# A change to a kernel

A Trainium2 kernel in raw Bass. Each change is traced through the code before it is run; then its result is given, and at the end why.

## The inputs

From the reference program:

~~~python
D_MODEL = 1024
BATCH = 1
SEQ = 512
DEPTH = 1
DEC_BATCH = 1
DEC_SEQ = 32
PAST_LEN = 512
CHUNK = 64
MIX_WIDTH = D_MODEL
WIDTH_A = MIX_WIDTH // 2
WIDTH_B = MIX_WIDTH - WIDTH_A
IN_COLS = 3 * WIDTH_A + 2 * WIDTH_B
CONV_A = 3
CONV_B = 31
N_KEYS = 128
N_EXPERTS = N_KEYS * N_KEYS
PEER_HEADS = 8
PEER_TOPK = 16
D_KEY = 128
PEER_BLOCK = 128
EPS = 1e-6
kernel_name = 'hymba_style_conv_hybrid_peer_stream_step'
_drawn_inputs = setup_inputs
def setup_inputs(seed: int = 0) -> dict:
    key = jax.random.key(seed)
    ks = jax.random.split(key, 20)
    f32 = jnp.float32
    def nrm(k, shape, scale):
        return jax.random.normal(k, shape, f32) * scale
    def gain(k, shape):
        return 1.0 + 0.05 * jax.random.normal(k, shape, f32)
    return {
        'x_prompt': nrm(ks[0], (BATCH, SEQ, D_MODEL), 1.0),
        'x_sample': nrm(ks[1], (DEC_BATCH, DEC_SEQ, D_MODEL), 1.0),
        'cache_conv_a': nrm(ks[2], (DEPTH, DEC_BATCH, CONV_A - 1, WIDTH_A), 1.0),
        'cache_conv_b': nrm(ks[3], (DEPTH, DEC_BATCH, CONV_B - 1, WIDTH_B), 1.0),
        'norm_mix_g': gain(ks[4], (DEPTH, D_MODEL)),
        'w_in': nrm(ks[5], (DEPTH, D_MODEL, IN_COLS), D_MODEL ** -0.5),
        'conv_a_w': nrm(ks[6], (DEPTH, CONV_A, WIDTH_A), CONV_A ** -0.5),
        'conv_b_w': nrm(ks[7], (DEPTH, CONV_B, WIDTH_B), CONV_B ** -0.5),
        'conv_b_b': nrm(ks[8], (DEPTH, WIDTH_B), 0.02),
        'conv_norm_g': gain(ks[9], (DEPTH, WIDTH_B)),
        'conv_norm_b': nrm(ks[10], (DEPTH, WIDTH_B), 0.02),
        'out_norm_a_g': gain(ks[11], (DEPTH, WIDTH_A)),
        'out_norm_b_g': gain(ks[12], (DEPTH, WIDTH_B)),
        'w_out': nrm(ks[13], (DEPTH, MIX_WIDTH, D_MODEL), MIX_WIDTH ** -0.5),
        'norm_ffn_g': gain(ks[14], (DEPTH, D_MODEL)),
        'w_q': nrm(ks[15], (DEPTH, D_MODEL, PEER_HEADS * 2 * D_KEY), D_MODEL ** -0.5),
        'sub_keys': nrm(ks[16], (DEPTH, PEER_HEADS, 2, N_KEYS, D_KEY), D_KEY ** -0.5),
        'u_experts': nrm(ks[17], (DEPTH, N_EXPERTS, D_MODEL), D_MODEL ** -0.5),
        'v_experts': nrm(ks[18], (DEPTH, N_EXPERTS, D_MODEL), PEER_HEADS ** -0.5),
        'final_norm_g': gain(ks[19], (D_MODEL,)),
    }
def setup_inputs(seed=0):
    import zlib
    import numpy as np
    out = dict(_drawn_inputs(seed))
    spreads = {}
    factors = {'conv_norm_b': 3.316}
    for name, (base, spread) in spreads.items():
        noise = np.random.default_rng([zlib.crc32(name.encode()), seed]).standard_normal(out[name].shape)
        drawn = base * np.exp(spread * noise) if base else spread * noise
        out[name] = __import__('jax').numpy.asarray(drawn.astype(out[name].dtype))
    for name, factor in factors.items():
        out[name] = (out[name] * factor).astype(out[name].dtype)
    return out
~~~

## The kernel

This version passes the check below. Parts that the changes do not touch are left out, as marked.

~~~python
from contextlib import ExitStack
import concourse.bass as bass
from concourse import mybir
F32 = mybir.dt.float32
F32R = mybir.dt.float32r
U32 = mybir.dt.uint32
I32 = mybir.dt.int32
F16 = mybir.dt.float16
ALU = mybir.AluOpType
ACT = mybir.ActivationFunctionType
AX_X = mybir.AxisListType.X
P = 128
D = 1024
KC = D // P
T_PROMPT, T_SAMPLE = 512, 32
T = T_PROMPT + T_SAMPLE
HALF = T // 2
WIDTH = 512
WC = WIDTH // P
TAPS_A, TAPS_B = 3, 31
HIST_A, HIST_B = TAPS_A - 1, TAPS_B - 1
PAD_A = 2 * HIST_A + T
PAD_B = 2 * HIST_B + T
HEADS, TOPK, NKEYS = 8, 16, 128
TILES = (T + P - 1) // P
EPS = 1e-6
RING = 4
N_IN, N_OUT, N_Q = 5 * WC, KC, 2 * HEADS
N_U = NKEYS
GROUP = 8
GROUPS = NKEYS // GROUP
N_V = GROUPS * KC
FIRST_OUT = N_IN
FIRST_Q = FIRST_OUT + N_OUT
FIRST_U = FIRST_Q + N_Q
FIRST_V = FIRST_U + N_U
N_UNITS = FIRST_V + N_V
GATE_UP = 2.0 ** 14
GT = 32
GTS = T // GT
BATCH = 4
BATCHES = GT // BATCH
U_BEFORE = 10
U_AFTER = N_U // RING - U_BEFORE - GTS
PARAMS = {}
N_PARAMS = 0
# ... lines 47 to 51 left out
CACHE_A = WC * 2 * HIST_A
N_CACHE = CACHE_A + WC * 2 * HIST_B
def build(nc, stream, x_t, params, sub_keys, y_t, caches):
    gates_dram = nc.dram_tensor("gates_dram", (GTS, P, NKEYS, GT), F32, kind="Internal").ap()
    acts_dram = nc.dram_tensor("acts_dram", (N_U, P, T), F32, kind="Internal").ap()
    with ExitStack() as ctx:
        def sb_in(stack, name, shape, dt=F32):
            return stack.enter_context(nc.sbuf_tensor(name, shape, dt))
        def sb(name, shape, dt=F32):
            return sb_in(ctx, name, shape, dt)
        def sem(name):
            return ctx.enter_context(nc.semaphore(name))
        par = sb("par", [P, N_PARAMS])
        hid = sb("hid", [P, KC, T])
        mov_hi = sb("mov_hi", [P, KC, T], F32R)
        mov_lo = sb("mov_lo", [P, KC, T], F32R)
        raw = sb("raw", [P, RING, KC * P])
        w_hi = sb("w_hi", [P, RING, KC * P], F32R)
        w_lo = sb("w_lo", [P, RING, KC * P], F32R)
# ... lines 71 to 75 left out
        std = sb("std", [P, T])
        rstd = sb("rstd", [P, T])
        cache_out = sb("cache_out", [P, N_CACHE])
        mixer = ExitStack()
        proj = sb_in(mixer, "proj", [P, N_IN, T])
# ... lines 81 to 83 left out
        nrm = sb_in(mixer, "nrm", [P, KC, T])
        sq = sb_in(mixer, "sq", [P, KC, T])
# ... lines 86 to 125 left out
        final = ExitStack()
        sq_f = sb_in(final, "sq_f", [P, KC, T])
        y_sb = sb_in(final, "y_sb", [P, KC, T])
        final.close()
        ps_unit = ctx.enter_context(nc.psum_tensor("ps_unit", [P, 4, 512], F32))
        ps_misc = ctx.enter_context(nc.psum_tensor("ps_misc", [P, 4, 512], F32))
        params_in = sem("params_in")
        x_in = sem("x_in")
        keys_in = sem("keys_in")
        raw_in = [sem(f"raw_in{s}") for s in range(RING)]
        hi_made = sem("hi_made")
        lo_made = sem("lo_made")
        unit_done = sem("unit_done")
        act_took = sem("act_took")
        dve_took = sem("dve_took")
        consts_made = sem("consts_made")
        iota_made = sem("iota_made")
        ident_made = sem("ident_made")
        sq_made = sem("sq_made")
        sum_done = sem("sum_done")
        std_made = sem("std_made")
        nrm_made = sem("nrm_made")
        mov_hi_made = sem("mov_hi_made")
        mov_lo_made = sem("mov_lo_made")
        conv_b_made = sem("conv_b_made")
        ya_made = sem("ya_made")
        centred = sem("centred")
        scaled_b = sem("scaled_b")
        silu_made = sem("silu_made")
# ... lines 155 to 175 left out
        def par_col(name, i, n=1):
            return par[:, PARAMS[name] + i:PARAMS[name] + i + n]
        def halves(ap):
            return ap.rearrange("p (a b) -> p a b", a=2)
        def unit_psum(j):
            return ps_unit[:, 2 * (j % 2):2 * (j % 2) + 2, 0:HALF]
        def sum_psum(pair_of_banks):
            return ps_misc[:, 2 * pair_of_banks:2 * pair_of_banks + 2, 0:HALF]
        @block.sync
        def _(sp):
            def load(lap, j):
                if not (isinstance(lap, int) and lap == 0):
                    sp.wait_ge(hi_made, RING * (lap - 1) + j + 1)
                    sp.wait_ge(lo_made, RING * (lap - 1) + j + 1)
                src = stream[bass.ds(RING * lap + j, 1)].rearrange("a p n -> p (a n)")
                sp.dma_start(raw[:, j, :], src).then_inc(raw_in[j], 16)
            def load_acts(half, q):
                for n in (2 * q, 2 * q + 1):
                    sp.wait_ge(act_saved[n], 16 * (half + 1))
                acts = acts_dram[bass.ds(4 * half + 2 * q, 2)].rearrange("e p t -> p e t")
                sp.dma_start(acts_in[:, q], acts).then_inc(acts_back[q], 16)
            def load_gates(pair_lap, s):
                g = gates_dram[:, :, bass.ds(4 * (2 * pair_lap + s), 4), :].rearrange("g p e t -> p g (e t)")
                sp.dma_start(gates_in[:, s].rearrange("p g e t -> p g (e t)"), g).then_inc(gates_back[s], 16)
            sp.dma_start(hid[:], x_t).then_inc(x_in, 16)
            sp.dma_start(par[:], params).then_inc(params_in, 16)
            for j in range(RING):
                load(0, j)
            with sp.Fori(1, FIRST_V // RING - 4) as lap:
                for j in range(RING):
                    load(lap, j)
            sp.wait_ge(g_saved[0], 16 * ((GTS + 1) // 2))
            sp.wait_ge(g_saved[1], 16 * (GTS // 2))
            for s in range(2):
                load_gates(0, s)
                load_acts(0, s)
            with sp.Fori(FIRST_V // RING - 4, FIRST_V // RING) as lap:
                for j in range(RING):
                    load(lap, j)
            sp.wait_ge(prod_made, 2)
            load_acts(1, 0)
            def value_lap(pair_lap, s, gates_too=True):
                v = 8 * pair_lap + 4 * s
                sp.wait_ge(prod_made, v + 4)
                if gates_too:
                    load_gates(pair_lap + 1, s)
                load_acts(2 * pair_lap + s + 1, 1)
                for j in range(RING):
                    if j == 2 and gates_too:
                        sp.wait_ge(prod_made, v + 6)
                        load_acts(2 * pair_lap + s + 2, 0)
                    load(2 * pair_lap + s + FIRST_V // RING, j)
            with sp.Fori(0, GROUPS - 1) as pair_lap:
                value_lap(pair_lap, 0)
                value_lap(pair_lap, 1)
            value_lap(GROUPS - 1, 0, gates_too=False)
            for j in range(RING):
                load(N_UNITS // RING - 1, j)
            sp.wait_ge(y_saved, 16 * KC)
            sp.wait_ge(cache_saved, 16)
        @block.gpsimd
        def _(pool):
            nc.gpsimd.memset(ones[:], 1.0).then_inc(consts_made, 1)
            nc.gpsimd.memset(eps[:], EPS).then_inc(consts_made, 1)
            nc.gpsimd.iota(iota_i[:], [[1, P]], base=0, channel_multiplier=0).then_inc(iota_made, 1)
            nc.gpsimd.memset(ident[:], 0.0).then_inc(ident_made, 1)
            pool.wait_ge(ident_made, 1)
            nc.gpsimd.affine_select(out=ident[:], in_=ident[:], compare_op=ALU.not_equal, fill=1.0, base=0,
                                    pattern=[[-1, P]], channel_multiplier=1).then_inc(ident_made, 1)
            def split_low(lap, j):
                pool.wait_ge(raw_in[j], 16 * (lap + 1))
                pool.wait_ge(hi_made, RING * lap + j + 1)
                if not (isinstance(lap, int) and lap == 0):
                    pool.wait_ge(unit_done, RING * (lap - 1) + j + 1)
                nc.gpsimd.tensor_tensor(w_lo[:, j, :], raw[:, j, :], w_hi[:, j, :].bitcast(F32),
                                        ALU.subtract).then_inc(lo_made, 1)
            for j in range(RING):
                split_low(0, j)
            with pool.Fori(1, N_UNITS // RING) as lap:
                for j in range(RING):
                    split_low(lap, j)
        @block.tensor
        def _(pe):
            def unit(lap, j, hi, lo):
                u = RING * lap + j
                pe.wait_ge(hi_made, u + 1)
                pe.wait_ge(lo_made, u + 1)
                out = unit_psum(j)
                for k in range(KC):
                    for n, (w, m) in enumerate(((w_hi, hi), (w_hi, lo), (w_lo, hi))):
                        for a in range(2):
                            last = nc.tensor.matmul(out[:, a, :], w[:, j, k * P:(k + 1) * P],
                                                    m[:, k, a * HALF:(a + 1) * HALF],
                                                    start=(k == 0 and n == 0), stop=(k == KC - 1 and n == 2))
                last.then_inc(unit_done, 1)
            def channel_sum(src, chunks, to):
                for k in range(chunks):
                    for a in range(2):
                        last = nc.tensor.matmul(sum_psum(to)[:, a, :], ones[:], src(k)[:, a * HALF:(a + 1) * HALF],
                                                start=(k == 0), stop=(k == chunks - 1))
                last.then_inc(sum_done, 1)
            pe.wait_ge(consts_made, 2)
            pe.wait_ge(sq_made, KC)
            channel_sum(lambda k: sq[:, k], KC, 0)
            pe.wait_ge(mov_hi_made, KC)
            pe.wait_ge(mov_lo_made, KC)
            for j in range(RING):
                if j >= 2:
                    pe.wait_ge(act_took, j - 1)
                unit(0, j, mov_hi, mov_lo)
            with pe.Fori(1, N_IN // RING) as lap:
                for j in range(RING):
                    pe.wait_ge(act_took, RING * lap + j - 1)
                    unit(lap, j, mov_hi, mov_lo)
            pe.wait_ge(conv_b_made, WC)
            channel_sum(lambda c: proj[:, 2 * c], WC, 0)
            pe.wait_ge(sq_made, KC + WC)
            channel_sum(lambda c: sq[:, WC + c], WC, 1)
            pe.wait_ge(std_made, 2)
            pe.wait_ge(sq_made, KC + 2 * WC)
            channel_sum(lambda c: sq[:, c], WC, 1)
            pe.wait_ge(sq_made, KC + 3 * WC)
            channel_sum(lambda c: sq[:, c], WC, 0)
            pe.wait_ge(mov_hi_made, 2 * KC)
            pe.wait_ge(mov_lo_made, 2 * KC)
            pe.wait_ge(act_took, N_IN)
            for n in range(N_OUT):
                if n >= 2:
                    pe.wait_ge(dve_took, n - 1)
                unit(FIRST_OUT // RING + n // RING, n % RING, mov_hi, mov_lo)
            pe.wait_ge(sq_made, 2 * KC + 3 * WC)
            channel_sum(lambda k: sq[:, k], KC, 0)
            pe.wait_ge(mov_hi_made, 3 * KC)
            pe.wait_ge(mov_lo_made, 3 * KC)
            pe.wait_ge(dve_took, N_OUT)
            pe.wait_ge(keys_in, 16)
            def head_scores(head, s):
                pe.wait_ge(act_took, N_IN + 2 * head + 2)
                if not (isinstance(head, int) and head == 0):
                    pe.wait_ge(scores_took, head)
                for t in range(TILES):
                    n = min(P, T - t * P)
                    for side in range(2):
                        last = nc.tensor.matmul(ps_misc[0:n, t // 2, (t % 2) * 256 + side * P:(t % 2) * 256 + side * P + P],
                                                q_ring[:, 2 * s + side, t * P:t * P + n],
                                                key_view(head, s, side), start=True, stop=True)
                last.then_inc(scores_done, 1)
            def key_view(head, s, side):
                return keys[:, bass.ds(2 * head + side, 1), :].rearrange("p a n -> p (a n)")
# ... lines 325 to 338 left out
            def u_unit(lap, j):
                pe.wait_ge(act_took, N_IN + N_Q + RING * lap + j - 1)
                unit(FIRST_U // RING + lap, j, mov_hi, mov_lo)
# ... lines 342 to 360 left out
            def gate_batch(tg, b):
                n = BATCHES * tg + b
                pe.wait_ge(hot_made, n + 1)
                if not (isinstance(tg, int) and tg == 0 and b < 4):
                    pe.wait_ge(g_took, n - 3)
                for x in range(BATCH):
                    for m, g in enumerate((gated_hi, gated_lo)):
                        last = nc.tensor.matmul(ps_misc[:, b % 4, x * P:(x + 1) * P], hot_j[:, b % 2, x],
                                                g[:, b % 2, x], start=(m == 0), stop=(m == 1))
                last.then_inc(g_done, 1)
            def gate_group(tg):
                for j in range(RING):
                    gate_batch(tg, 2 * j)
                    gate_batch(tg, 2 * j + 1)
                    u_unit(tg + U_BEFORE, j)
# ... lines 376 to 378 left out
            with pe.Fori(N_U // RING - U_AFTER, N_U // RING) as lap:
                for j in range(RING):
                    u_unit(lap, j)
            def value_group(pair_lap, s):
                g = 2 * pair_lap + s
                pe.wait_ge(prod_made, GROUP * (g + 1))
                for n in range(KC):
                    first = isinstance(pair_lap, int) and pair_lap == 0 and s == 0 and n < 2
                    if not first:
                        pe.wait_ge(dve_took, N_OUT + KC * g + n - 1)
                    unit(FIRST_V // RING + 2 * g + n // RING, n % RING, prod_hi[:, s], prod_lo[:, s])
            pe.wait_ge(act_took, N_IN + N_Q + N_U)
            value_group(0, 0)
            value_group(0, 1)
            with pe.Fori(1, GROUPS // 2) as pair_lap:
                value_group(pair_lap, 0)
                value_group(pair_lap, 1)
            pe.wait_ge(sq_made, 3 * KC + 3 * WC)
            channel_sum(lambda k: sq_f[:, k], KC, 0)
        @block.scalar
        def _(act):
            def split_high(lap, j):
                lap, j = lap + j // RING, j % RING
                act.wait_ge(raw_in[j], 16 * (lap + 1))
                if not (isinstance(lap, int) and lap == 0):
                    act.wait_ge(unit_done, RING * (lap - 1) + j + 1)
                nc.scalar.activation(w_hi[:, j, :], raw[:, j, :], ACT.Copy).then_inc(hi_made, 1)
            def take(lap, j, out, func=ACT.Copy):
                act.wait_ge(unit_done, RING * lap + j + 1)
                nc.scalar.activation(halves(out), unit_psum(j), func).then_inc(act_took, 1)
            def root(n, to, scale):
                act.wait_ge(sum_done, n)
                nc.scalar.activation(halves(std[:]), sum_psum(to), ACT.Sqrt, bias=eps[:], scale=scale).then_inc(std_made, 1)
            def mov_high(n0, chunks):
                for n, k in enumerate(chunks):
                    act.wait_ge(nrm_made, n0 + n + 1)
                    nc.scalar.activation(mov_hi[:, k], nrm[:, k], ACT.Copy).then_inc(mov_hi_made, 1)
            act.wait_ge(x_in, 16)
            act.wait_ge(consts_made, 2)
            for k in range(KC):
                nc.scalar.activation(sq[:, k], hid[:, k], ACT.Square).then_inc(sq_made, 1)
            split_high(0, 0)
            split_high(0, 1)
            root(1, 0, 1.0 / D)
            mov_high(0, range(KC))
            def mix_unit(lap, j, func):
                split_high(lap, j + 2)
                out = proj[:, bass.ds(RING * lap + j, 1)].rearrange("p a t -> p (a t)")
                take(lap, j, out, func)
# ... lines 428 to 430 left out
            with act.Fori(2 * WC // RING, N_IN // RING) as lap:
                for j in range(RING):
                    mix_unit(lap, j, ACT.Copy)
            for c in range(WC):
                act.wait_ge(ya_made, c + 1)
                nc.scalar.activation(sq[:, WC + c], proj[:, 2 * WC + 3 * c], ACT.Square).then_inc(sq_made, 1)
            root(3, 1, 1.0 / WIDTH)
            mov_high(KC, range(WC))
            act.wait_ge(cache_made, 1)
            act.dma_start(caches, cache_out[:]).then_inc(cache_saved, 16)
            for c in range(WC):
                act.wait_ge(centred, c + 1)
                nc.scalar.activation(sq[:, c], proj[:, 2 * c], ACT.Square).then_inc(sq_made, 1)
            root(4, 1, 1.0 / WIDTH)
            for c in range(WC):
                act.wait_ge(scaled_b, c + 1)
                nc.scalar.activation(proj[:, 2 * c + 1], proj[:, 2 * c], ACT.Silu, bias=par_col("conv_norm_b", c),
                                     scale=par_col("conv_norm_g", c)).then_inc(silu_made, 1)
            for c in range(WC):
                act.wait_ge(silu_made, c + 1)
                nc.scalar.activation(sq[:, c], proj[:, 2 * c + 1], ACT.Square).then_inc(sq_made, 1)
            root(5, 0, 1.0 / WIDTH)
            mov_high(KC + WC, range(WC, KC))
            for n in range(N_OUT):
                split_high(FIRST_OUT // RING, n + 2)
                act.wait_ge(dve_took, n + 1)
                nc.scalar.activation(sq[:, n], hid[:, n], ACT.Square).then_inc(sq_made, 1)
            root(6, 0, 1.0 / D)
            mov_high(2 * KC, range(KC))
            def take_scores(head):
                act.wait_ge(scores_done, head + 1)
                for b in range(2):
                    nc.scalar.activation(
                        scores[:, bass.ds(head, 1), 2 * b:2 * b + 2, :].rearrange("p a t n -> p (a t n)"),
                        ps_misc[:, b, :], ACT.Copy)
                nc.scalar.activation(
                    scores[0:T_SAMPLE, bass.ds(head, 1), TILES - 1, :].rearrange("p a n -> p (a n)"),
                    ps_misc[0:T_SAMPLE, 2, 0:2 * NKEYS], ACT.Copy).then_inc(scores_took, 1)
            def q_unit(lap, j):
                split_high(FIRST_Q // RING + lap, j + 2)
                take(FIRST_Q // RING + lap, j, q_ring[:, j])
# ... lines 472 to 484 left out
            def spill(lap, j):
                act.wait_ge(act_took, N_IN + N_Q + RING * lap + j + 1)
                dst = acts_dram[bass.ds(RING * lap + j, 1)].rearrange("a p t -> p (a t)")
                act.dma_start(dst, act_ring[:, j % 2]).then_inc(act_saved[j], 16)
            def u_unit(lap, j, first=False, between=None):
                split_high(FIRST_U // RING + lap, j + 2)
                if not first:
                    act.wait_ge(act_saved[(j + 2) % RING], 16 * (lap + j // 2))
                if between:
                    between()
                take(FIRST_U // RING + lap, j, act_ring[:, j % 2], ACT.Gelu)
                spill(lap, j)
# ... lines 497 to 511 left out
            def take_gates(tg, s, b):
                act.wait_ge(g_done, BATCHES * tg + b + 1)
                nc.scalar.activation(gates[:, s, :, BATCH * b:BATCH * (b + 1)].rearrange("p i t -> p t i"),
                                     ps_misc[:, b % 4, :].rearrange("p (t i) -> p t i", t=BATCH),
                                     ACT.Copy, scale=1.0 / GATE_UP).then_inc(g_took, 1)
            def gate_group(tg, s, first):
                for j in range(RING):
                    def between():
                        if j == 0 and not first:
                            act.wait_ge(g_saved[s], 8 * (tg - s))
                        take_gates(tg, s, 2 * j)
                        take_gates(tg, s, 2 * j + 1)
                    u_unit(U_BEFORE + tg, j, between=between)
                act.wait_ge(g_took, BATCHES * (tg + 1))
                dst = gates_dram[bass.ds(tg, 1)].rearrange("a p i t -> p (a i t)")
                act.dma_start(dst, gates[:, s].rearrange("p i t -> p (i t)")).then_inc(g_saved[s], 16)
# ... lines 528 to 536 left out
            with act.Fori(FIRST_V // RING, N_UNITS // RING - 1) as lap:
                for j in range(RING):
                    split_high(lap, j + 2)
            for j in range(2):
                split_high(N_UNITS // RING - 1, j + 2)
            for n in range(KC):
                act.wait_ge(dve_took, N_OUT + N_V - KC + n + 1)
                nc.scalar.activation(sq_f[:, n], hid[:, n], ACT.Square).then_inc(sq_made, 1)
            root(7, 0, 1.0 / D)
            for k in range(KC):
# ... lines 547 to 549 left out
        def _(dve):
            count = {"n": 0, "loop": 0}
            def step(ins):
                ins.then_inc(dve_step, 1)
                count["n"] += 1
            def settle():
                dve.wait_ge(dve_step, count["n"] + count["loop"])
            def settle_for_max():
                settle()
                dve.sem_inc(dve_step, 1)
                count["n"] += 1
            def norm_chunks(n_std, src, gains, chunks):
                dve.wait_ge(std_made, n_std)
                step(nc.vector.reciprocal(rstd[:], std[:]))
                settle()
                for k in chunks:
                    nc.vector.scalar_tensor_tensor(out=nrm[:, k], in0=src(k), scalar=gains(k), in1=rstd[:],
                                                   op0=ALU.mult, op1=ALU.mult).then_inc(nrm_made, 1)
            def mov_low(n0, chunks):
                for n, k in enumerate(chunks):
                    dve.wait_ge(mov_hi_made, n0 + n + 1)
                    dve.wait_ge(nrm_made, n0 + n + 1)
                    nc.vector.tensor_tensor(mov_lo[:, k], nrm[:, k], mov_hi[:, k].bitcast(F32),
                                            ALU.subtract).then_inc(mov_lo_made, 1)
            dve.wait_ge(params_in, 16)
            nc.vector.memset(pad_a[:, :, 0:HIST_A], 0.0)
            nc.vector.memset(pad_b[:, :, 0:HIST_B], 0.0)
            nc.vector.tensor_copy(pad_a[:, :, HIST_A + T_PROMPT:2 * HIST_A + T_PROMPT],
                                  par_col("hist_a", 0, WC * HIST_A).rearrange("p (c n) -> p c n", c=WC))
            step(nc.vector.tensor_copy(pad_b[:, :, HIST_B + T_PROMPT:2 * HIST_B + T_PROMPT],
                                       par_col("hist_b", 0, WC * HIST_B).rearrange("p (c n) -> p c n", c=WC)))
            dve.wait_ge(x_in, 16)
            norm_chunks(1, lambda k: hid[:, k], lambda k: par_col("mix_g", k), range(KC))
            mov_low(0, range(KC))
            def causal_conv(pad, hist, taps, weight, bias, out, c):
                n = hist + T
                acc = conv[:, 0:n]
                if bias is None:
                    step(nc.vector.tensor_scalar(acc, pad[:, c, 0:n], weight(0), None, ALU.mult))
                else:
                    step(nc.vector.tensor_scalar(acc, pad[:, c, 0:n], weight(0), bias, ALU.mult, ALU.add))
                settle()
                for k in range(1, taps - 1):
                    step(nc.vector.scalar_tensor_tensor(out=acc, in0=pad[:, c, k:k + n], scalar=weight(k), in1=acc,
                                                        op0=ALU.mult, op1=ALU.add))
                    settle()
                for at, to, m in ((0, 0, T_PROMPT), (T_PROMPT + hist, T_PROMPT, T_SAMPLE)):
                    last = nc.vector.scalar_tensor_tensor(
                        out=out[:, to:to + m], in0=pad[:, c, at + taps - 1:at + taps - 1 + m],
                        scalar=weight(taps - 1), in1=conv[:, at:at + m], op0=ALU.mult, op1=ALU.add)
                return last
# ... lines 601 to 609 left out
            for c in range(WC):
# ... lines 611 to 616 left out
                step(causal_conv(pad_a, HIST_A, TAPS_A, lambda k: par_col("conv_a_w", c * TAPS_A + k), None, h, c))
                settle()
                nc.vector.tensor_tensor(h, h, b, ALU.mult).then_inc(ya_made, 1)
            for pad, hist, at in ((pad_a, HIST_A, 0), (pad_b, HIST_B, CACHE_A)):
                out = cache_out[:, at:at + WC * 2 * hist].rearrange("p (c s n) -> p c s n", c=WC, s=2)
                nc.vector.tensor_copy(out[:, :, 0, :], pad[:, :, T_PROMPT:T_PROMPT + hist])
                last = nc.vector.tensor_copy(out[:, :, 1, :], pad[:, :, 2 * hist + T - hist:2 * hist + T])
            last.then_inc(cache_made, 1)
            dve.wait_ge(sum_done, 2)
            mean = conv[:, 0:T]
            step(nc.vector.tensor_scalar(halves(mean), sum_psum(0), 1.0 / WIDTH, None, ALU.mult))
            settle()
            for c in range(WC):
                nc.vector.tensor_tensor(proj[:, 2 * c], proj[:, 2 * c], mean, ALU.subtract).then_inc(centred, 1)
            norm_chunks(2, lambda c: proj[:, 2 * WC + 3 * c], lambda c: par_col("out_a_g", c), range(WC))
            mov_low(KC, range(WC))
            dve.wait_ge(std_made, 3)
            step(nc.vector.reciprocal(rstd[:], std[:]))
            settle()
            dve.wait_ge(centred, WC)
            for c in range(WC):
                nc.vector.tensor_tensor(proj[:, 2 * c], proj[:, 2 * c], rstd[:], ALU.mult).then_inc(scaled_b, 1)
            dve.wait_ge(silu_made, WC)
            norm_chunks(4, lambda k: proj[:, 2 * (k - WC) + 1], lambda k: par_col("out_b_g", k - WC), range(WC, KC))
            mov_low(KC + WC, range(WC, KC))
            for n in range(N_OUT):
                dve.wait_ge(unit_done, FIRST_OUT + n + 1)
                nc.vector.tensor_tensor(halves(hid[:, n]), halves(hid[:, n]), unit_psum(n), ALU.add).then_inc(dve_took, 1)
            dve.wait_ge(dve_took, N_OUT)
            norm_chunks(5, lambda k: hid[:, k], lambda k: par_col("ffn_g", k), range(KC))
            mov_low(2 * KC, range(KC))
            dve.wait_ge(iota_made, 1)
            dve.wait_ge(mov_lo_made, 3 * KC)
            step(nc.vector.tensor_copy(iota[:], iota_i[:]))
            settle()
# ... lines 652 to 654 left out
            LOWEST = -3.0e38
            with dve.Fori(0, HEADS) as head:
                PER_HEAD = 27
# ... lines 658 to 796 left out
            def collect(pair_lap, s, n):
                g = 2 * pair_lap + s
                dve.wait_ge(unit_done, FIRST_V + KC * g + n + 1)
                nc.vector.tensor_tensor(halves(hid[:, n]), halves(hid[:, n]), unit_psum(n), ALU.add).then_inc(dve_took, 1)
# ... lines 801 to 810 left out
            for n in range(KC):
                collect(GROUPS // 2 - 1, 1, n)
            count["n"] += 2 * N_U
            dve.wait_ge(dve_took, N_OUT + N_V)
            dve.wait_ge(std_made, 6)
            step(nc.vector.reciprocal(rstd[:], std[:]))
            settle()
            for k in range(KC):
                nc.vector.scalar_tensor_tensor(out=y_sb[:, k], in0=hid[:, k], scalar=par_col("final_g", k), in1=rstd[:],
                                               op0=ALU.mult, op1=ALU.mult).then_inc(y_made, 1)
def kernel(x_prompt, x_sample, cache_conv_a, cache_conv_b, norm_mix_g, w_in, conv_a_w, conv_b_w, conv_b_b,
           conv_norm_g, conv_norm_b, out_norm_a_g, out_norm_b_g, w_out, norm_ffn_g, w_q, sub_keys, u_experts,
# ... lines 823 to 826 left out
    def columns(w):
        w = np.asarray(w).reshape(KC, P, -1, P)
        return w.transpose(2, 1, 0, 3).reshape(-1, P, KC * P)
    def per_channel(a, chunks):
        a = np.asarray(a).reshape(chunks, P, -1)
        return a.transpose(1, 0, 2).reshape(P, -1)
    w_in_units = columns(w_in[0])
    order = [n * WC + c for c in range(WC) for n in (3, 4)] + [n * WC + c for c in range(WC) for n in (0, 1, 2)]
    u = np.asarray(u_experts[0]).reshape(NKEYS, P, KC, P).transpose(0, 3, 2, 1).reshape(N_U, P, KC * P)
    v = np.asarray(v_experts[0]).reshape(GROUPS, GROUP, P, KC, P).transpose(0, 3, 2, 1, 4).reshape(N_V, P, GROUP * P)
    stream = np.concatenate([w_in_units[order], columns(w_out[0]), columns(w_q[0]), u, v])
    x = np.concatenate([np.asarray(x_prompt[0]), np.asarray(x_sample[0])])
    x_t = np.ascontiguousarray(x.reshape(T, KC, P).transpose(2, 1, 0))
    params = np.concatenate([
# ... lines 841 to 844 left out
        per_channel(np.asarray(cache_conv_a[0, 0]).T, WC), per_channel(np.asarray(cache_conv_b[0, 0]).T, WC)], axis=1)
# ... lines 846 to 848 left out
    ins = [nc.dram_tensor(name, a.shape, mybir.dt.from_np(a.dtype), kind="ExternalInput").ap()
           for name, a in arrays.items()]
    y_t = nc.dram_tensor("y_t", (P, KC, T), F32, kind="ExternalOutput").ap()
    caches = nc.dram_tensor("caches", (P, N_CACHE), F32, kind="ExternalOutput").ap()
# ... lines 853 to 855 left out
    def cache(at, hist, which):
        c = got["caches"][:, at:at + WC * 2 * hist].reshape(P, WC, 2, hist)[:, :, which]
        return np.ascontiguousarray(c.transpose(2, 1, 0).reshape(1, 1, hist, WIDTH))
# ... lines 859 to 861 left out
~~~

## The check

Each version is built for the chip and then run in the instruction-level simulator with its race detector on. The run must end, and the outputs must be finite and agree with the reference within bounds. A version can fail by a data race, a semaphore race, a deadlock, NaN or inf, wrong values, a read of memory that it has not written, or a refusal by the build. The simulator fills memory that was never written with NaN and refuses most reads of bytes that still belong to an earlier tile.

## Change 1, to the kernel above

~~~diff
--- before.py
+++ after.py
@@ -24,12 +24,14 @@
 HEADS, TOPK, NKEYS = 8, 16, 128
 TILES = (T + P - 1) // P
 EPS = 1e-6
+XQ = 4
 RING = 4
 N_IN, N_OUT, N_Q = 5 * WC, KC, 2 * HEADS
 N_U = NKEYS
 GROUP = 8
 GROUPS = NKEYS // GROUP
 N_V = GROUPS * KC
+OUTPUTS = 2 * KC
 FIRST_OUT = N_IN
 FIRST_Q = FIRST_OUT + N_OUT
 FIRST_U = FIRST_Q + N_Q
@@ -40,7 +42,7 @@
 GTS = T // GT
 BATCH = 4
 BATCHES = GT // BATCH
-U_BEFORE = 10
+U_BEFORE = 11
 U_AFTER = N_U // RING - U_BEFORE - GTS
 PARAMS = {}
 N_PARAMS = 0
@@ -130,7 +132,7 @@
         ps_unit = ctx.enter_context(nc.psum_tensor("ps_unit", [P, 4, 512], F32))
         ps_misc = ctx.enter_context(nc.psum_tensor("ps_misc", [P, 4, 512], F32))
         params_in = sem("params_in")
-        x_in = sem("x_in")
+        x_in = [sem(f"x_in{q}") for q in range(XQ)]
         keys_in = sem("keys_in")
         raw_in = [sem(f"raw_in{s}") for s in range(RING)]
         hi_made = sem("hi_made")
@@ -142,8 +144,11 @@
         iota_made = sem("iota_made")
         ident_made = sem("ident_made")
         sq_made = sem("sq_made")
+        out_half_done = sem("out_half_done")
+        hid_made = sem("hid_made")
         sum_done = sem("sum_done")
         std_made = sem("std_made")
+        rstd_made = sem("rstd_made")
         nrm_made = sem("nrm_made")
         mov_hi_made = sem("mov_hi_made")
         mov_lo_made = sem("mov_lo_made")
@@ -197,11 +202,14 @@
             def load_gates(pair_lap, s):
                 g = gates_dram[:, :, bass.ds(4 * (2 * pair_lap + s), 4), :].rearrange("g p e t -> p g (e t)")
                 sp.dma_start(gates_in[:, s].rearrange("p g e t -> p g (e t)"), g).then_inc(gates_back[s], 16)
-            sp.dma_start(hid[:], x_t).then_inc(x_in, 16)
-            sp.dma_start(par[:], params).then_inc(params_in, 16)
+            for q in range(XQ):
+                part = slice(q * KC // XQ, (q + 1) * KC // XQ)
+                sp.dma_start(hid[:, part], x_t[:, part]).then_inc(x_in[q], 16)
+                if q == 0:
+                    sp.dma_start(par[:], params).then_inc(params_in, 16)
             for j in range(RING):
                 load(0, j)
-            with sp.Fori(1, FIRST_V // RING - 4) as lap:
+            with sp.Fori(1, FIRST_V // RING - U_AFTER + 1) as lap:
                 for j in range(RING):
                     load(lap, j)
             sp.wait_ge(g_saved[0], 16 * ((GTS + 1) // 2))
@@ -209,7 +217,7 @@
             for s in range(2):
                 load_gates(0, s)
                 load_acts(0, s)
-            with sp.Fori(FIRST_V // RING - 4, FIRST_V // RING) as lap:
+            with sp.Fori(FIRST_V // RING - U_AFTER + 1, FIRST_V // RING) as lap:
                 for j in range(RING):
                     load(lap, j)
             sp.wait_ge(prod_made, 2)
@@ -268,15 +276,17 @@
                                                     m[:, k, a * HALF:(a + 1) * HALF],
                                                     start=(k == 0 and n == 0), stop=(k == KC - 1 and n == 2))
                 last.then_inc(unit_done, 1)
-            def channel_sum(src, chunks, to):
-                for k in range(chunks):
+            def channel_sum(src, ks, chunks, to, n_sq=None):
+                for k in ks:
+                    if n_sq is not None:
+                        pe.wait_ge(sq_made, n_sq + k + 1)
                     for a in range(2):
                         last = nc.tensor.matmul(sum_psum(to)[:, a, :], ones[:], src(k)[:, a * HALF:(a + 1) * HALF],
                                                 start=(k == 0), stop=(k == chunks - 1))
-                last.then_inc(sum_done, 1)
+                    if k == chunks - 1:
+                        last.then_inc(sum_done, 1)
             pe.wait_ge(consts_made, 2)
-            pe.wait_ge(sq_made, KC)
-            channel_sum(lambda k: sq[:, k], KC, 0)
+            channel_sum(lambda k: sq[:, k], range(KC), KC, 0, 0)
             pe.wait_ge(mov_hi_made, KC)
             pe.wait_ge(mov_lo_made, KC)
             for j in range(RING):
@@ -287,27 +297,48 @@
                 for j in range(RING):
                     pe.wait_ge(act_took, RING * lap + j - 1)
                     unit(lap, j, mov_hi, mov_lo)
+            def out_unit(group, n):
+                j = n % RING
+                u = FIRST_OUT + group * WC + n
+                pe.wait_ge(hi_made, u + 1)
+                pe.wait_ge(lo_made, u + 1)
+                for o in range(2):
+                    q = KC * group + 2 * n + o
+                    if q >= 2:
+                        pe.wait_ge(dve_took, q - 1)
+                    out = unit_psum(o)
+                    for k in range(WC):
+                        for m, (w, mov) in enumerate(((w_hi, mov_hi), (w_hi, mov_lo), (w_lo, mov_hi))):
+                            for a in range(2):
+                                at = (WC * o + k) * P
+                                last = nc.tensor.matmul(out[:, a, :], w[:, j, at:at + P],
+                                                        mov[:, WC * group + k, a * HALF:(a + 1) * HALF],
+                                                        start=(k == 0 and m == 0), stop=(k == WC - 1 and m == 2))
+                    last.then_inc(unit_done if o else out_half_done, 1)
             pe.wait_ge(conv_b_made, WC)
-            channel_sum(lambda c: proj[:, 2 * c], WC, 0)
-            pe.wait_ge(sq_made, KC + WC)
-            channel_sum(lambda c: sq[:, WC + c], WC, 1)
+            channel_sum(lambda c: proj[:, 2 * c], range(WC), WC, 0)
+            channel_sum(lambda c: sq[:, WC + c], range(WC), WC, 1, KC)
+            pe.wait_ge(mov_hi_made, KC + WC)
+            pe.wait_ge(mov_lo_made, KC + WC)
+            pe.wait_ge(act_took, N_IN)
+            out_unit(0, 0)
+            out_unit(0, 1)
+            pe.wait_ge(centred, WC)
+            channel_sum(lambda c: sq[:, c], range(WC), WC, 0, KC + WC)
+            out_unit(0, 2)
+            out_unit(0, 3)
             pe.wait_ge(std_made, 2)
-            pe.wait_ge(sq_made, KC + 2 * WC)
-            channel_sum(lambda c: sq[:, c], WC, 1)
-            pe.wait_ge(sq_made, KC + 3 * WC)
-            channel_sum(lambda c: sq[:, c], WC, 0)
+            channel_sum(lambda c: sq[:, c], range(WC), WC, 1, KC + 2 * WC)
             pe.wait_ge(mov_hi_made, 2 * KC)
             pe.wait_ge(mov_lo_made, 2 * KC)
-            pe.wait_ge(act_took, N_IN)
-            for n in range(N_OUT):
-                if n >= 2:
-                    pe.wait_ge(dve_took, n - 1)
-                unit(FIRST_OUT // RING + n // RING, n % RING, mov_hi, mov_lo)
-            pe.wait_ge(sq_made, 2 * KC + 3 * WC)
-            channel_sum(lambda k: sq[:, k], KC, 0)
+            for n in range(WC):
+                out_unit(1, n)
+                if n > 0:
+                    channel_sum(lambda k: sq[:, k], range(2 * n - 2, 2 * n), KC, 0, KC + 3 * WC)
+            channel_sum(lambda k: sq[:, k], range(KC - 2, KC), KC, 0, KC + 3 * WC)
             pe.wait_ge(mov_hi_made, 3 * KC)
             pe.wait_ge(mov_lo_made, 3 * KC)
-            pe.wait_ge(dve_took, N_OUT)
+            pe.wait_ge(dve_took, OUTPUTS)
             pe.wait_ge(keys_in, 16)
             def head_scores(head, s):
                 pe.wait_ge(act_took, N_IN + 2 * head + 2)
@@ -379,22 +410,25 @@
             with pe.Fori(N_U // RING - U_AFTER, N_U // RING) as lap:
                 for j in range(RING):
                     u_unit(lap, j)
-            def value_group(pair_lap, s):
+            def value_group(pair_lap, s, final=False):
                 g = 2 * pair_lap + s
                 pe.wait_ge(prod_made, GROUP * (g + 1))
                 for n in range(KC):
                     first = isinstance(pair_lap, int) and pair_lap == 0 and s == 0 and n < 2
                     if not first:
-                        pe.wait_ge(dve_took, N_OUT + KC * g + n - 1)
+                        pe.wait_ge(dve_took, OUTPUTS + KC * g + n - 1)
                     unit(FIRST_V // RING + 2 * g + n // RING, n % RING, prod_hi[:, s], prod_lo[:, s])
+                    if final and n >= 2:
+                        channel_sum(lambda k: sq_f[:, k], (n - 2,), KC, 0, 2 * KC + 3 * WC)
             pe.wait_ge(act_took, N_IN + N_Q + N_U)
             value_group(0, 0)
             value_group(0, 1)
-            with pe.Fori(1, GROUPS // 2) as pair_lap:
+            with pe.Fori(1, GROUPS // 2 - 1) as pair_lap:
                 value_group(pair_lap, 0)
                 value_group(pair_lap, 1)
-            pe.wait_ge(sq_made, 3 * KC + 3 * WC)
-            channel_sum(lambda k: sq_f[:, k], KC, 0)
+            value_group(GROUPS // 2 - 1, 0)
+            value_group(GROUPS // 2 - 1, 1, final=True)
+            channel_sum(lambda k: sq_f[:, k], range(KC - 2, KC), KC, 0, 2 * KC + 3 * WC)
         @block.scalar
         def _(act):
             def split_high(lap, j):
@@ -413,9 +447,9 @@
                 for n, k in enumerate(chunks):
                     act.wait_ge(nrm_made, n0 + n + 1)
                     nc.scalar.activation(mov_hi[:, k], nrm[:, k], ACT.Copy).then_inc(mov_hi_made, 1)
-            act.wait_ge(x_in, 16)
             act.wait_ge(consts_made, 2)
             for k in range(KC):
+                act.wait_ge(x_in[k * XQ // KC], 16)
                 nc.scalar.activation(sq[:, k], hid[:, k], ACT.Square).then_inc(sq_made, 1)
             split_high(0, 0)
             split_high(0, 1)
@@ -431,17 +465,23 @@
             with act.Fori(2 * WC // RING, N_IN // RING) as lap:
                 for j in range(RING):
                     mix_unit(lap, j, ACT.Copy)
+            first_out = FIRST_OUT // RING
+            split_high(first_out, 2)
+            split_high(first_out, 3)
             for c in range(WC):
                 act.wait_ge(ya_made, c + 1)
                 nc.scalar.activation(sq[:, WC + c], proj[:, 2 * WC + 3 * c], ACT.Square).then_inc(sq_made, 1)
+            mov_high(KC, range(WC))
             root(3, 1, 1.0 / WIDTH)
-            mov_high(KC, range(WC))
             act.wait_ge(cache_made, 1)
             act.dma_start(caches, cache_out[:]).then_inc(cache_saved, 16)
             for c in range(WC):
                 act.wait_ge(centred, c + 1)
                 nc.scalar.activation(sq[:, c], proj[:, 2 * c], ACT.Square).then_inc(sq_made, 1)
-            root(4, 1, 1.0 / WIDTH)
+            split_high(first_out + 1, 0)
+            split_high(first_out + 1, 1)
+            act.wait_ge(rstd_made, 2)
+            root(4, 0, 1.0 / WIDTH)
             for c in range(WC):
                 act.wait_ge(scaled_b, c + 1)
                 nc.scalar.activation(proj[:, 2 * c + 1], proj[:, 2 * c], ACT.Silu, bias=par_col("conv_norm_b", c),
@@ -449,11 +489,14 @@
             for c in range(WC):
                 act.wait_ge(silu_made, c + 1)
                 nc.scalar.activation(sq[:, c], proj[:, 2 * c + 1], ACT.Square).then_inc(sq_made, 1)
-            root(5, 0, 1.0 / WIDTH)
             mov_high(KC + WC, range(WC, KC))
-            for n in range(N_OUT):
-                split_high(FIRST_OUT // RING, n + 2)
-                act.wait_ge(dve_took, n + 1)
+            root(5, 1, 1.0 / WIDTH)
+            split_high(first_out + 1, 2)
+            split_high(first_out + 1, 3)
+            for n in range(KC):
+                if n in (2, 4):
+                    split_high(FIRST_Q // RING, n // 2 - 1)
+                act.wait_ge(hid_made, n + 1)
                 nc.scalar.activation(sq[:, n], hid[:, n], ACT.Square).then_inc(sq_made, 1)
             root(6, 0, 1.0 / D)
             mov_high(2 * KC, range(KC))
@@ -540,7 +583,7 @@
             for j in range(2):
                 split_high(N_UNITS // RING - 1, j + 2)
             for n in range(KC):
-                act.wait_ge(dve_took, N_OUT + N_V - KC + n + 1)
+                act.wait_ge(dve_took, OUTPUTS + N_V - KC + n + 1)
                 nc.scalar.activation(sq_f[:, n], hid[:, n], ACT.Square).then_inc(sq_made, 1)
             root(7, 0, 1.0 / D)
             for k in range(KC):
@@ -560,8 +603,8 @@
                 count["n"] += 1
             def norm_chunks(n_std, src, gains, chunks):
                 dve.wait_ge(std_made, n_std)
-                step(nc.vector.reciprocal(rstd[:], std[:]))
-                settle()
+                nc.vector.reciprocal(rstd[:], std[:]).then_inc(rstd_made, 1)
+                dve.wait_ge(rstd_made, n_std)
                 for k in chunks:
                     nc.vector.scalar_tensor_tensor(out=nrm[:, k], in0=src(k), scalar=gains(k), in1=rstd[:],
                                                    op0=ALU.mult, op1=ALU.mult).then_inc(nrm_made, 1)
@@ -578,7 +621,8 @@
                                   par_col("hist_a", 0, WC * HIST_A).rearrange("p (c n) -> p c n", c=WC))
             step(nc.vector.tensor_copy(pad_b[:, :, HIST_B + T_PROMPT:2 * HIST_B + T_PROMPT],
                                        par_col("hist_b", 0, WC * HIST_B).rearrange("p (c n) -> p c n", c=WC)))
-            dve.wait_ge(x_in, 16)
+            for q in range(XQ):
+                dve.wait_ge(x_in[q], 16)
             norm_chunks(1, lambda k: hid[:, k], lambda k: par_col("mix_g", k), range(KC))
             mov_low(0, range(KC))
             def causal_conv(pad, hist, taps, weight, bias, out, c):
@@ -617,32 +661,60 @@
                 step(causal_conv(pad_a, HIST_A, TAPS_A, lambda k: par_col("conv_a_w", c * TAPS_A + k), None, h, c))
                 settle()
                 nc.vector.tensor_tensor(h, h, b, ALU.mult).then_inc(ya_made, 1)
+                dve.wait_ge(ya_made, c + 1)
+                nc.vector.tensor_scalar(nrm[:, c], h, par_col("out_a_g", c), None, ALU.mult).then_inc(nrm_made, 1)
             for pad, hist, at in ((pad_a, HIST_A, 0), (pad_b, HIST_B, CACHE_A)):
                 out = cache_out[:, at:at + WC * 2 * hist].rearrange("p (c s n) -> p c s n", c=WC, s=2)
                 nc.vector.tensor_copy(out[:, :, 0, :], pad[:, :, T_PROMPT:T_PROMPT + hist])
                 last = nc.vector.tensor_copy(out[:, :, 1, :], pad[:, :, 2 * hist + T - hist:2 * hist + T])
             last.then_inc(cache_made, 1)
+            mov_low(KC, range(WC))
             dve.wait_ge(sum_done, 2)
             mean = conv[:, 0:T]
             step(nc.vector.tensor_scalar(halves(mean), sum_psum(0), 1.0 / WIDTH, None, ALU.mult))
             settle()
             for c in range(WC):
                 nc.vector.tensor_tensor(proj[:, 2 * c], proj[:, 2 * c], mean, ALU.subtract).then_inc(centred, 1)
-            norm_chunks(2, lambda c: proj[:, 2 * WC + 3 * c], lambda c: par_col("out_a_g", c), range(WC))
-            mov_low(KC, range(WC))
+            rstd_a, rstd_b, part = proj[:, 2 * WC + 1], proj[:, 2 * WC + 2], (proj[:, 2 * WC + 4], proj[:, 2 * WC + 5])
+            def add_output(q, factor):
+                n = FIRST_OUT + q // 2
+                if q % 2:
+                    dve.wait_ge(unit_done, n + 1)
+                else:
+                    dve.wait_ge(out_half_done, q // 2 + 1)
+                k = q % KC
+                nc.vector.tensor_tensor(halves(part[q % 2]), unit_psum(q), halves(factor), ALU.mult).then_inc(dve_took, 1)
+                dve.wait_ge(dve_took, q + 1)
+                ins = nc.vector.tensor_tensor(hid[:, k], hid[:, k], part[q % 2], ALU.add)
+                if q < KC:
+                    step(ins)
+                else:
+                    ins.then_inc(hid_made, 1)
+            dve.wait_ge(std_made, 2)
+            nc.vector.reciprocal(rstd_a, std[:]).then_inc(rstd_made, 1)
+            dve.wait_ge(rstd_made, 2)
+            for q in range(WC):
+                add_output(q, rstd_a)
             dve.wait_ge(std_made, 3)
-            step(nc.vector.reciprocal(rstd[:], std[:]))
-            settle()
+            nc.vector.reciprocal(rstd[:], std[:]).then_inc(rstd_made, 1)
+            dve.wait_ge(rstd_made, 3)
             dve.wait_ge(centred, WC)
             for c in range(WC):
                 nc.vector.tensor_tensor(proj[:, 2 * c], proj[:, 2 * c], rstd[:], ALU.mult).then_inc(scaled_b, 1)
-            dve.wait_ge(silu_made, WC)
-            norm_chunks(4, lambda k: proj[:, 2 * (k - WC) + 1], lambda k: par_col("out_b_g", k - WC), range(WC, KC))
+            for q in range(WC, KC):
+                add_output(q, rstd_a)
+            for c in range(WC):
+                dve.wait_ge(silu_made, c + 1)
+                nc.vector.tensor_scalar(nrm[:, WC + c], proj[:, 2 * c + 1], par_col("out_b_g", c), None,
+                                        ALU.mult).then_inc(nrm_made, 1)
             mov_low(KC + WC, range(WC, KC))
-            for n in range(N_OUT):
-                dve.wait_ge(unit_done, FIRST_OUT + n + 1)
-                nc.vector.tensor_tensor(halves(hid[:, n]), halves(hid[:, n]), unit_psum(n), ALU.add).then_inc(dve_took, 1)
-            dve.wait_ge(dve_took, N_OUT)
+            dve.wait_ge(std_made, 4)
+            nc.vector.reciprocal(rstd_b, std[:]).then_inc(rstd_made, 1)
+            dve.wait_ge(rstd_made, 4)
+            settle()
+            for q in range(KC, OUTPUTS):
+                add_output(q, rstd_b)
+            dve.wait_ge(hid_made, KC)
             norm_chunks(5, lambda k: hid[:, k], lambda k: par_col("ffn_g", k), range(KC))
             mov_low(2 * KC, range(KC))
             dve.wait_ge(iota_made, 1)
@@ -811,10 +883,10 @@
             for n in range(KC):
                 collect(GROUPS // 2 - 1, 1, n)
             count["n"] += 2 * N_U
-            dve.wait_ge(dve_took, N_OUT + N_V)
+            dve.wait_ge(dve_took, OUTPUTS + N_V)
             dve.wait_ge(std_made, 6)
-            step(nc.vector.reciprocal(rstd[:], std[:]))
-            settle()
+            nc.vector.reciprocal(rstd[:], std[:]).then_inc(rstd_made, 1)
+            dve.wait_ge(rstd_made, 6)
             for k in range(KC):
                 nc.vector.scalar_tensor_tensor(out=y_sb[:, k], in0=hid[:, k], scalar=par_col("final_g", k), in1=rstd[:],
                                                op0=ALU.mult, op1=ALU.mult).then_inc(y_made, 1)
@@ -834,7 +906,9 @@
     order = [n * WC + c for c in range(WC) for n in (3, 4)] + [n * WC + c for c in range(WC) for n in (0, 1, 2)]
     u = np.asarray(u_experts[0]).reshape(NKEYS, P, KC, P).transpose(0, 3, 2, 1).reshape(N_U, P, KC * P)
     v = np.asarray(v_experts[0]).reshape(GROUPS, GROUP, P, KC, P).transpose(0, 3, 2, 1, 4).reshape(N_V, P, GROUP * P)
-    stream = np.concatenate([w_in_units[order], columns(w_out[0]), columns(w_q[0]), u, v])
+    w_out_units = np.asarray(w_out[0]).reshape(2, WC, P, KC // 2, 2, P).transpose(0, 3, 2, 4, 1, 5)
+    w_out_units = w_out_units.reshape(N_OUT, P, KC * P)
+    stream = np.concatenate([w_in_units[order], w_out_units, columns(w_q[0]), u, v])
     x = np.concatenate([np.asarray(x_prompt[0]), np.asarray(x_sample[0])])
     x_t = np.ascontiguousarray(x.reshape(T, KC, P).transpose(2, 1, 0))
     params = np.concatenate([
~~~

### Trace

1. The diff, in order.
 - Constants: `XQ = 4`, `OUTPUTS = 2 * KC` = 16. `U_BEFORE` goes 10 to 11, so `U_AFTER` = 32 − 11 − 17 = 4.
 - Semaphores: `x_in` becomes four; `out_half_done`, `hid_made` and `rstd_made` are new.
 - sync: `hid` loads in four parts, and the lap split moves to `FIRST_V // RING - U_AFTER + 1`.
 - PE: `channel_sum` takes `ks` and waits per chunk. `out_unit` splits each output unit into two half contractions in the `ps_unit` bank pairs. Sums interleave with output units and, in the last `value_group`, with value units.
 - ACT: splits, `mov_high` and `root` are reordered; `root(4, 0)` and `root(5, 1)` swap `ps_misc` pairs.
 - DVE: raw gains go into `nrm`; `add_output` scales and adds into `hid`; `rstd_a`, `rstd_b` and `part` reuse `proj`.
 - Host: `w_out_units` is a new layout.

2. Input load. Part q holds chunks 2q and 2q+1. ACT waits `x_in[k * XQ // KC]` = `x_in[k//2]`; DVE waits all four. `par` keeps its own semaphore. Closed.

3. Lap split. FIRST_V = 20+8+16+128 = 172, so `FIRST_V // RING` = 43 and the boundary is 43 − 4 + 1 = 40, against 39 before. Gate groups run at stream laps 11+11 = 22 to 38; the last also splits lap 39's first slots. Lap 39 is loaded before the sync queue waits on `g_saved`, so the groups can finish. Other uses of `U_BEFORE` fall in omitted lines.

4. Does the host layout match? Indices (g, k, p, n, o, col) become (g, n, p, o, k, col): unit 4g+n, column (4o+k)·128. `out_unit` reads `at = (WC * o + k) * P` with `mov` chunk 4g+k, and `add_output` uses chunk q % 8 = 2n+o. They agree.

5. Counts. `sq_made`: 8, then 12, 16, 20, 28, then 29 to 36 for the final squares. The waits are 1..8, 9..12, 13..16, 17..20, 21..28 and 28+k+1. `sum_done` rises only at the last chunk, giving 1..7. `std_made` is 1..6 and `rstd_made` 1..6, each reciprocal waiting on its own number. `nrm_made` is 8, 12, 16, matching `mov_high` and `mov_low`. All agree.

6. `mov_high(KC, ...)` now precedes `root(3)`, whose `sum_done` wait covered the input units. Can it overwrite `mov_hi[:, 0:4]` under a matmul? `split_high(first_out, 3)` before it waits `unit_done` >= 4·4+3+1 = 20, so all input units are complete. `mov_low` waits on that `mov_hi_made`. Closed.

7. PSUM. Output step q uses `unit_psum(q % 2)` and, from q = 2, waits `dve_took` >= q − 1, the completed read of q − 2. `act_took` >= N_IN guards the first. In `ps_misc`, sum 4 enters pair 0 after `centred`, hence after the mean was read. Sum 5 enters pair 1 after `std_made` 2. Sum 6 enters pair 0 only once `sq_made` is 21, after `root(4)` read it. `root(4)` overwrites `std` only after `rstd_made` 2. Closed.

8. The aliases are `proj` 9, 10, 12 and 13. The `ya` chunks are 8, 11, 14 and 17, so none is hit. The first alias write follows `std_made` 2, after all of conv A. Within `add_output` the multiply is waited for by `dve_took` q+1. `hid` adds 0..7 are covered by `settle()` before q = 8, and the later ones by `hid_made`. VectorE gets one PSUM input per instruction, as the Trainium skill's PSUM page requires. Closed.

9. Could the output phase lock? ACT's `split_high(6, 0)` and `(6, 1)` wait `unit_done` 21 and 22, from `out_unit(0,0)` and `out_unit(0,1)`. Those need `dve_took` up to 2, which needs `std_made` 2, from `root(3)` earlier on ACT. PE then sums the centred squares, already issued by ACT, giving `root(4)`. `out_unit(0,3)` needs `dve_took` 5 and 6, after `root(4)`. In group 1, squares 0 and 1 need `hid_made` 2 from `out_unit(1,0)`. The split at n = 2 waits `unit_done` 25, already reached; the one at n = 4 waits 26, from `out_unit(1,1)`. PE asks for squares 0,1 after unit 1, 2,3 after unit 2 and 4,5 after unit 3. Each is reachable, so this phase finishes.

10. Does the final interleave keep the same property? N_UNITS = 172+128 = 300, so laps run 0..74. Group 15 is units 292..299, value n being unit 292+n. Its new lines are `if final and n >= 2:` and `channel_sum(lambda k: sq_f[:, k], (n - 2,), KC, 0, 2 * KC + 3 * WC)`. At n = 2 PE issues unit 294, making `unit_done` 295, and then waits `sq_made` >= 28+0+1 = 29 before it can issue unit 295.

11. Who raises `sq_made` to 29? ACT's square of `hid[:, 0]` into `sq_f[:, 0]`. Before it, in the same queue, stand `split_high(N_UNITS // RING - 1, j + 2)` for j = 0, 1, that is `(74, 2)` and `(74, 3)`; the diff leaves them there. The loop before them ends at lap 73 with units 294..297. `split_high` waits `unit_done` >= `RING * (lap - 1) + j + 1`: for (74, 2) 292+2+1 = 295, met by unit 294; for (74, 3) 296, which only unit 295 can give.

12. Is there an escape? `unit_done` is raised only by PE's units, and unit 295 follows the blocked wait in PE's program. The ACT wait blocks its queue, which the Trainium skill's PSUM page gives as strict FIFO, so the square cannot pass it. Could `sq_made` already be 29 through omitted ACT lines? The old code's final wait was 3·8+3·4 = 36, exactly 28 plus eight final squares; an extra increment would have let it pass before the last square. So the count is 28. DVE can finish `collect` for n = 0..2, so `dve_took` is not the missing piece. PE waits for ACT's square, ACT for unit 295, and unit 295 stands behind PE's wait. The cycle holds on every schedule.

13. Weighing. Every earlier place closes on the printed lines, though omitted lines leave some gates unseen. The cycle of steps 10 to 12 depends only on program order and counts, is reached after the earlier groups, and is certain. The forecast is a hang in the last value group, with `unit_done` at 295 and `sq_made` at 28.

Verdict before the run: it deadlocks (chance of passing: 3 in 100).

### Result

The version deadlocked.

~~~text
DeadlockException: Deadlock detected!
simulate(): machine quiescent with 29 timeline(s) still parked — deadlock:
  core 0 I-399: parked on SemWait { wait: SyncWait { sync_type: semaphore, id: 157, ant_name: Some("y_saved"), wait_mode: sem_ge_imm, wait_value: Some(128), wait_reg: None }, receive_overhead_ns: 0 }
  core 0 I-466: parked on SemWait { wait: SyncWait { sync_type: semaphore, id: 110, ant_name: Some("hi_made"), wait_mode: sem_ge_reg, wait_value: None, wait_reg: Some("Pool_tmp_462") }, receive_overhead_ns: 8 }
  core 0 I-5552: parked on SemWait { wait: SyncWait { sync_type: semaphore, id: 118, ant_name: Some("sq_made"), wait_mode: sem_ge_imm, wait_value: Some(29), wait_reg: None }, receive_overhead_ns: 29 }
  core 0 I-6963: parked on SemWait { wait: SyncWait { sync_type: semaphore, id: 112, ant_name: Some("unit_done"), wait_mode: sem_ge_imm, wait_value: Some(296), wait_reg: None }, receive_overhead_ns: 8 }
[cut]
~~~

## Trying a fix

Steps 10 to 12 found it: PE parks on `sq_made` 29, ACT on `unit_done` 296 in `split_high` for (74, 3); Pool's `hi_made` and sync's `y_saved` waits likely follow; the rest is cut. Square 0 must precede that split; reordering ACT keeps PE's interleave.

~~~diff
--- before.py
+++ after.py
@@ -581,7 +581,7 @@
                 for j in range(RING):
                     split_high(lap, j + 2)
-            for j in range(2):
-                split_high(N_UNITS // RING - 1, j + 2)
             for n in range(KC):
+                if n < 2:
+                    split_high(N_UNITS // RING - 1, n + 2)
                 act.wait_ge(dve_took, OUTPUTS + N_V - KC + n + 1)
                 nc.scalar.activation(sq_f[:, n], hid[:, n], ACT.Square).then_inc(sq_made, 1)
~~~

Split (74, 2) needs `unit_done` 295, from unit 294, before PE's first final wait. Square 0 then releases unit 295, whose 296 admits split (74, 3) and square 1. Both splits precede units 298 and 299, and later squares need only collected units. Counts and memory stay unchanged. Square 0 now runs before unit 295 completes, but `sq_f` was already written beside later units. The remaining risk is a race in left-out lines that the hang hid. Chance of passing: 88 in 100.

The patched version passed the check.

The patch cures the fault: the run ends, values agree and no race is reported, with PE's interleave intact; it was not run on a chip. It adds no wait and gives up nothing of the change. "Square 0 must precede that split" holds only while PE waits for square 0 before it issues unit 295; starting the sums one unit later would also break the cycle, though no run tried it.

## Why change 1 failed

The deciding rule comes from the code: a wait must not stand ahead of the increment that its own satisfaction needs. Before the change PE summed the final squares only after all units, so both splits could pass first.

On hardware the run would hang too: PE and ACT would each wait on the other (inferred from the code, not run). The Trainium skill's hang page names unsatisfiable semaphore waits as a cause of hangs.

The trace in hindsight. The trace's forecast was right; steps 10 to 12 decided it and hold. The message also bears out step 12's inference that `sq_made` stood at 28, which had rested partly on left-out ACT lines: PE's own earlier wait for 28 had passed, and its wait for 29 had not. The output phase of step 9 and the lap split of step 3 did not hang; the patched version keeps both and passes.

To carry over. When a sum is interleaved with the units that feed it, list everything queued on the producing engine ahead of each awaited increment, and check that none of it waits, directly or through another engine, for a unit issued after the wait for that increment.
